# A change to a kernel

A Trainium2 kernel in raw Bass. Each change is traced through the code before it is run; then its result is given, and at the end why.

## The inputs

From the reference program:

~~~python
D_MODEL = 1024
BATCH = 1
SEQ = 256
DEPTH = 2
DEC_BATCH = 8
DEC_SEQ = 1
PAST_LEN = 1024
PAGE_SIZE = 128
N_MIXERS = 2
N_CONV_LAYERS = (DEPTH + 1) // 2
N_ATTN_LAYERS = DEPTH // 2
PLE_DIM = 256
EPS = 1e-6
D_CONV = D_MODEL
CONV_WIDTH = 31
N_HEADS = 16
QK_NOPE_DIM = 64
QK_ROPE_DIM = 32
V_HEAD_DIM = 64
Q_LORA = 384
KV_LORA = 256
ROPE_THETA = 10000.0
ATTN_SCALE = 1.0 / math.sqrt(QK_NOPE_DIM + QK_ROPE_DIM)
Q_BLOCK = 128
N_GROUPS = 4
EXPERTS_PER_GROUP = 8
N_EXPERTS = N_GROUPS * EXPERTS_PER_GROUP
TOP_K = 2
D_EXPERT = 256
kernel_name = "hybrid_conv_mla_hmoe_decode_step"
~~~

The reference program's inputs, by name, type and shape:

~~~text
x_prompt: float32 [1, 256, 1024]
x_sample: float32 [8, 1, 1024]
p_prompt: float32 [2, 1, 256, 256]
p_sample: float32 [2, 8, 1, 256]
state_conv: float32 [1, 8, 30, 1024]
cache_ckv: float32 [80, 1, 128, 256]
cache_kpe: float32 [80, 1, 128, 32]
page_table: int32 [8, 8]
norm_mix: float32 [2, 1024]
norm_ffn: float32 [2, 1024]
norm_final: float32 [1024]
conv_w_pw1: float32 [1, 1024, 2048]
conv_b_pw1: float32 [1, 2048]
conv_w_dw: float32 [1, 31, 1024]
conv_b_dw: float32 [1, 1024]
conv_ln_g: float32 [1, 1024]
conv_ln_b: float32 [1, 1024]
conv_w_pw2: float32 [1, 1024, 1024]
mla_w_dq: float32 [1, 1024, 384]
mla_g_q: float32 [1, 384]
mla_w_uq: float32 [1, 384, 1536]
mla_w_dkv: float32 [1, 1024, 288]
mla_g_kv: float32 [1, 256]
mla_w_uk: float32 [1, 256, 16, 64]
mla_w_uv: float32 [1, 256, 16, 64]
mla_w_o: float32 [1, 1024, 1024]
moe_w_group: float32 [2, 1024, 4]
moe_b_group: float32 [2, 4]
moe_w_expert: float32 [2, 1024, 32]
moe_b_expert: float32 [2, 32]
moe_w_gate: float32 [2, 32, 1024, 256]
moe_w_up: float32 [2, 32, 1024, 256]
moe_w_down: float32 [2, 32, 256, 1024]
ple_w_in: float32 [2, 256, 1024]
ple_g: float32 [2, 1024]
ple_w_gate: float32 [2, 1024, 1024]
~~~

## The kernel

This version passes the check below. Parts that the changes do not touch are left out, as marked.

~~~python
from contextlib import ExitStack
import numpy as np
import concourse.bass as bass
from concourse import mybir
F32 = mybir.dt.float32
I32 = mybir.dt.int32
U32 = mybir.dt.uint32
ALU = mybir.AluOpType
ACT = mybir.ActivationFunctionType
AX = mybir.AxisListType
P = 128
D = 1024
KD = D // P
TP, TS = 256, 8
T = TP + TS
TILES = [(0, 128), (128, 128), (256, TS)]
EPS = 1e-6
CW = 31
E, G, EG = 32, 4, 8
F = 256
FK = F // P
U = 32
NSTAT = 6
NSING = E - 2
NPR = NSING // 2 + 2
NGR = (NPR + 1) // 2
DOUBLE = 8
WINDOW = [0, 1, 2, 3, -1, 4, 5, 6, 7]
NSLOTS = 2 * U * NPR
FAR = 8192.0
NWIN = 2 * T // U
PLE = 256
H, DN, DR, DV = 16, 64, 32, 64
QL, KL = 384, 256
KQ, KK = QL // P, KL // P
PAGES, PAGE = 8, 128
PAST = PAGES * PAGE
SB = 4
HP = 32
SCALE = float(1.0 / np.sqrt(DN + DR))
NEG = -1e30
BIG = 3e38
SLOT = 2048
NSLOT = 9
ARENA = 22936
C_ID, C_ONE, C_TRI, C_ROT, C_COS, C_SIN = 0, 128, 256, 384, 512, 512 + T
C_MASK = C_SIN + T
C_IOTA = C_MASK + 384
C_GRP = C_IOTA + P
C_LATE = C_GRP + E
C_LAST = C_LATE + E
C_ROW = C_LAST + E
C_NEW = C_ROW + NGR
C_BAT = C_NEW + TS
C_EYE = C_BAT + TS // SB
C_ALL = C_EYE + 32
VEC = [("norm_mix", 2 * KD), ("norm_ffn", 2 * KD), ("ple_g", 2 * KD), ("norm_final", KD), ("conv_ln_g", KD),
       ("conv_ln_b", KD), ("conv_b_dw", KD), ("conv_b_pw1", 2 * KD), ("mla_g_q", KQ), ("mla_g_kv", KK)]
VCOL, NVEC = {}, 0
for _name, _n in VEC:
    VCOL[_name] = NVEC
    NVEC += _n
NQ, CG = 4, 32
TQ = (CW + NQ - 1) // NQ
# ... lines 65 to 71 stand in the diff
UNIT_A, UNIT_B, UNIT_C = (9, 10, 11), (14, 15, 12), (16, 17, 13)
HOME = []
for _l in range(2):
    _r = RINGS[_l]
    _u = [_r[0], UNIT_C, _r[1], UNIT_A, UNIT_B, _r[2]]
    _u += [(_r[0], _r[1], UNIT_A, UNIT_B, _r[2])[x % 5] for x in range(E - NSTAT)]
    HOME.append({e: _u[i] for i, e in enumerate(ORDER)})
RING_FIRST = [(0, 0), (0, 1), (0, 2), (2, 0)]
BESIDE = [(3, 0), (3, 1), (3, 2), (4, 2)]
BEHIND_MEANS = [(1, 2), (1, 0), (1, 1)]
RING_NEXT = [(2, 1), (2, 2), (5, 0), (5, 1)]
IN_NORMS = [(4, 0), (4, 1)]
RING_LAST = [(5, 2)]
MOE_STATIC = RING_FIRST + BESIDE + BEHIND_MEANS + RING_NEXT + IN_NORMS + RING_LAST
MOE_LATE = [(e, c) for e in (NSTAT, NSTAT + 1) for c in range(3)]
for _i in range(NSTAT + 2, E, 2):
    _a, _b = ORDER[_i:_i + 2]
    MOE_LATE += [(_a, 0), (_a, 1), (_b, 0), (_b, 1), (_a, 2), (_b, 2)]
def pair_of(e):
    if e >= NSING:
        return DOUBLE + e - NSING
    return e // 2 if e < 2 * DOUBLE else e // 2 + 2
def experts_of(q):
    if q in (DOUBLE, DOUBLE + 1):
        return q - DOUBLE + NSING, q - DOUBLE + NSING
    if q > DOUBLE:
        q -= 2
    return 2 * q, 2 * q + 1
G_PW1, G_PW2, G_PIN0, G_PG0 = 0, 8, 12, 13
G_DQ = G_PG0 + 4
G_DKV, G_UQ, G_UK, G_UV, G_WO = G_DQ + 2, G_DQ + 4, G_DQ + 7, G_DQ + 8, G_DQ + 9
G_PIN1 = G_WO + 4
G_PG1 = G_PIN1 + 1
NPIECE = G_PG1 + 4
G_PIN, G_PG = [G_PIN0, G_PIN1], [G_PG0, G_PG1]
def moe_pieces(l):
    return [(l, e, c) for e, c in MOE_STATIC + MOE_LATE]
PLACE, LOADS, BEFORE = {}, {}, {}
for _g in range(NPIECE):
    PLACE[_g] = (_g + (0 if _g < G_PG0 else 3 if _g < G_PG1 else 6)) % NSLOT
for _l in range(2):
    for _p in moe_pieces(_l):
        PLACE[_p] = HOME[_l][_p[1]][_p[2]]
_last, _times = {}, {}
for _p in [*range(G_PG0), *moe_pieces(0), *range(G_PG0, G_PG1), *moe_pieces(1), *range(G_PG1, NPIECE)]:
    _at = PLACE[_p]
    BEFORE[_p] = _last.get(_at)
    _last[_at] = _p
    _times[_at] = _times.get(_at, 0) + 1
    LOADS[_p] = 16 * _times[_at]
PIN_EARLY = 5
PIN_FIRST = [(5, 6, 7), (0, 1, 2)]
PIN_LAST = [(), (3, 4, 5, 6, 7)]
ADDED = {"n1": (0, KD - 3), "n3": (KD - 3, KD - 2), "n4": (2 * KD - 5, KD - 3), "n6": (3 * KD - 8, KD - 2)}
LG = 64
NORMS = []
SQ = {}
_n = 0
for _name, _c in [("n0", 8), ("ln", 8), ("n1", 8), ("n2", 8), ("n3", 8), ("q", KQ), ("kv", KK), ("n4", 8), ("n5", 8),
                  ("n6", 8)]:
    NORMS.append(_name if _name != 'ln' else 'lnv')
    SQ[_name] = _n
    _n += _c
def constants():
# ... lines 136 to 145 left out
    pos = np.concatenate([np.arange(TP), np.full(TS, PAST)]).astype(np.float32)
# ... lines 147 to 159 left out
    c[:, C_NEW:C_BAT] = np.arange(TS) % SB == i[:, None] // HP
    c[:, C_BAT:C_EYE] = np.arange(TS // SB) == i[:, None] // SB
    c[:, C_EYE:] = np.arange(CG) == i[:, None] % CG
    return c
def build(nc, a, out):
    NPOOL = a["cache_ckv"].shape[0]
    with ExitStack() as ctx:
        def sb(name, shape, dt=F32):
            return ctx.enter_context(nc.sbuf_tensor(name, shape, dt))
        def sem(name):
            return ctx.enter_context(nc.semaphore(name))
# ... lines 171 to 180 left out
        pages = sb("pages", [1, TS * PAGES], I32)
        arena = sb("arena", [P, ARENA])
        bank = [ctx.enter_context(nc.psum_tensor(f"bank{i}", [P, 512], F32)) for i in range(8)]
        def place(at, *shape):
            n = int(np.prod(shape))
            v = arena[:, at:at + n]
            if len(shape) == 2:
                v = v.rearrange("p (a b) -> p a b", a=shape[0])
            elif len(shape) == 3:
                v = v.rearrange("p (a b c) -> p a b c", a=shape[0], b=shape[1])
            return v, at + n
        uT, q = place(0, KD, UW)
        zT, q = place(q, KD, T)
        stT, q = place(q, KD, TS, CW)
        sgu, q = place(q, 4, T)
        uraw, q = place(q, 2, T)
        ctmp, q = place(q, TS, CW)
# ... lines 198 to 207 left out
        S, q = place(q, 2, 3, P)
# ... lines 209 to 252 left out
        qsT, q = place(q, KD + 3, TS)
        qpeS, q = place(q, 4, TS)
        oT, q = place(q, KD, T)
        wukT = oT.rearrange("p a b -> p (a b)")[:, 0:KD * KL].rearrange("p (a b) -> p a b", a=KD)
        ckvT, q = place(q, KK, T)
        kpeT, q = place(q, T)
        ckR, q = place(q, KL)
        qlat, q = place(q, KK, TS, HP)
        olat, q = place(q, KK, H, TS)
        qps, q = place(q, TS, HP)
# ... lines 263 to 270 left out
        page0, q = place(q, PAGES, 2 * KL)
        KPT, q = place(q, PAST)
        PTs, q = place(q, PAGES, P)
        qpr, q3 = place(q, 4, T)
        pp, q2 = place(q, PAST + 1)
        pnew, q2 = place(q2, TS)
# ... lines 277 to 280 left out
        orows = rstd[:, 0:KL]
# ... lines 282 to 291 left out
        PTn = PTn[0:TS, :]
        assert q <= ARENA, q
        page1 = xn_sq[:].rearrange("p a b c -> p (a b c)")[:, 0:PAGES * 2 * KL].rearrange("p (g f) -> p g f", g=PAGES)
        def halves(i):
            g = {2: (G_UQ, G_UQ + 1), 3: (G_UQ + 2, G_DKV + 1), 4: (G_DQ, G_DQ + 1)}[i]
            return [ring[:, PLACE[x], :].rearrange("p (g f) -> p g f", g=PAGES // 2) for x in g]
        CKX = [[x[:, 0:PAGES // 2], x[:, PAGES // 2:PAGES]] for x in (page0, page1)] + [halves(2), halves(3)]
        CKX += [halves(4)] + CKX[1:SB]
        CKT = [[x[:, :, KL:2 * KL].rearrange("p g (k t) -> p g k t", k=KK) for x in y] for y in CKX]
        ident = cst[:, C_ID:C_ID + P]
        ones = cst[:, C_ONE:C_ONE + P]
        tri = cst[:, C_TRI:C_TRI + P]
        full = [sem(f"bank_full{i}") for i in range(8)]
        free = [sem(f"bank_free{i}") for i in range(8)]
        w_in = [sem(f"w_in{i}") for i in range(NSLOT + 9)]
        s_cst, s_x, s_vec, s_dw, s_st, s_p, s_wr, s_pg = (sem("in_" + n) for n in
                                                         ("cst", "x", "vec", "dw", "st", "p", "wr", "pages"))
        s_tab = sem("in_tables")
        s_wq = sem("in_taps_by_block")
        s_uk = sem("in_ukT")
        s_sq = sem("squares")
        s_xn = sem("xn_chunks")
        s_acc = sem("squares_added")
        s_rs = sem("roots")
        s_inv = sem("inverse_roots")
        s_dve = sem("dve_steps")
        s_pl = sem("pool_steps")
        s_zc = sem("centred_chunks")
        s_zn = sem("normed_chunks")
        s_zs = sem("silu_chunks")
        s_zero = sem("pads_zeroed")
        s_dg = sem("tap_diagonals")
        s_sgu = sem("gating_sigmoids")
        s_glu = sem("gated_chunks")
        s_u4 = [sem(f"shifted{i}") for i in range(2)]
        s_u4p = sem("shifted_by_pool")
        s_ex = sem("router_exp")
        s_pre = sem("router_diffs")
        s_hot = sem("pair_masks")
        s_w = sem("pair_gates")
        s_slot = sem("pair_slots")
        s_S = sem("selection")
        s_xz = sem("last_tile_zeroed")
        s_perm = sem("expert_order")
        s_dgn = sem("row_diagonals")
        s_ga = [sem(f"gathered{i}") for i in range(2)]
        s_xe = [sem(f"group_in{i}") for i in range(2)]
        s_gu = sem("gate_up_done")
        s_sg = sem("silu_done")
        s_hid = sem("hidden_done")
        s_tr = sem("hidden_turned")
        s_ht = sem("hidden_T_in")
        s_dn = sem("down_done")
        s_out = sem("pair_out")
        s_gate = sem("group_gates")
        s_gt = sem("gate_halves")
        s_cb = sem("combined")
        s_add = sem("added_to_h")
        s_ple = sem("h_embedded")
        s_gb = sem("gates_done")
        x_ids, x_w, x_code, x_diag, x_bc, x_S, x_ga, x_xe, x_gu, x_sg, x_hid, x_tr, x_ht, x_dn, x_out, x_gate, x_cb, x_add, \
            x_next = ([sem(f"x{i}_{n}") for i in range(2)] for n in
                      ("ids", "w", "code", "diag", "spread", "sel", "gathered", "in", "gu", "silu", "hid", "tr", "ht", "down",
                       "out", "gate", "combined", "added", "next"))
        s_cq, s_ck, s_kpe, s_qp = (sem("mla_" + n) for n in ("cq", "ckv", "kpe", "qpe"))
# ... lines 357 to 362 stand in the diff
        t_ng, t_pe, t_pn, t_or = (sem("sam_" + n) for n in ("max", "exp", "new_p", "rows"))
        s_done = sem("stores")
        s_y = sem("y_stored")
        taken, used, turn = {}, [0] * 8, [0]
        def open_bank(pe, key):
            b = turn[0] % 8
            turn[0] += 1
            taken[key] = (b, used[b])
            if used[b]:
                pe.wait_ge(free[b], used[b])
            used[b] += 1
            return bank[b]
        def is_full(key):
            return full[taken[key][0]]
        def arrive(eng, key):
            b, u = taken[key]
            eng.wait_ge(full[b], u + 1)
            return bank[b]
        def is_free(key):
            return free[taken[key][0]]
        def freed(eng, key):
            b, u = taken[key]
            eng.wait_ge(free[b], u + 1)
        def slot(g):
            i = PLACE[g]
            if i < NSLOT:
                return ring[:, i, :]
            return aside[:, i - NSLOT, :] if i < 14 else aside_x[:, i - 14, :] if i < 16 else in_turn[:, i - 16, :]
        def landed(eng, g):
            eng.wait_ge(w_in[PLACE[g]], LOADS[g])
        def expert_gu(l, e):
            i = PLACE[l, e, 0]
            if i < NSLOT:
                return ring[:, i:i + 2, :]
            return aside[:, 0:2, :] if i < 14 else aside_x if i < 16 else in_turn
        def expert_down(l, e):
            return slot((l, e, 2))
        def expert_landed(eng, l, e, c):
            landed(eng, (l, e, c))
        def cols_of(j):
            return min(P, NSLOTS - P * j)
        CBANK = (6, 7, 0, 1)
        every = [(b, r) for b in range(NQ) for r in range(NQ)]
        def copies(eng, p):
            if p < PAIRS - 1:
                return {"sp": every[:8], "act": every[8:], "pool": []}[eng]
            return {"sp": every[:6], "act": every[6:11], "pool": every[11:]}[eng]
        def by_queue(p):
            return 16 * (len(copies("sp", p)) + len(copies("act", p)))
        def copied(eng, p):
            eng.wait_ge(s_u4[p % 2], sum(by_queue(x) for x in range(p % 2, p + 1, 2)))
            if copies("pool", p):
                eng.wait_ge(s_u4p, 16 * len(copies("pool", p)))
        def shift_blocks(eng, name, p):
            eng.wait_ge(s_glu, 2 * p + 2)
            if p == 0:
                eng.wait_ge(s_zero, 2)
            if p >= 2:
                arrive(eng, ("taps", 2 * (p - 2) + 1))
            for b, r in copies(name, p):
                eng.dma_start(shifted[p % 2][CG * r:CG * (r + 1), b],
                              uT[CG * b:CG * (b + 1), 2 * p:2 * p + 2, r:r + SW])\
# ... lines 425 to 429 left out
        def _(pe):
# ... lines 431 to 541 left out
            def moe(l):
# ... lines 543 to 621 left out
                def combine(j):
# ... lines 623 to 625 left out
                    at = KD * (gb + j)
                    for k in range(KD):
                        if k < 4 and j:
                            pe.wait_ge(s_add, at)
                        if k >= 4:
                            pe.wait_ge(s_add, at + k - 3)
# ... lines 632 to 699 left out
            def embed(l, norm):
                key = "n2" if l == 0 else "n5"
                sums = open_bank(pe, key)
                first = open_bank(pe, ("pg", l, 0))
                landed(pe, G_PG[l])
                for k in range(KD):
# ... lines 706 to 708 left out
                    if k == KD - 1:
                        t.then_inc(is_full(("pg", l, 0)), 1)
# ... lines 711 to 713 left out
                for m in range(1, KD):
# ... lines 715 to 717 left out
                    chunk(("pg", l, m), KD, lambda k: w[:, k, (m % 2) * P:(m % 2 + 1) * P], lambda k: xnT[:, k, :])
# ... lines 719 to 721 left out
            def dkv(k):
                return slot(G_DKV + k // 4)[:, 0:4 * (KL + P)].rearrange("p (k f) -> p k f", k=4)[:, k % 4, :]
# ... lines 724 to 732 left out
            chunk("kpe", KD, lambda k: dkv(k)[:, KL:KL + P], lambda k: xaT[:, k, :])
# ... lines 734 to 762 left out
            for k in range(KK):
                t = tr(ps[0:TS, k * P:(k + 1) * P], ckvT[:, k, TP:T], ident)
# ... lines 765 to 770 left out
            for c in range(KD):
                for odd in range(2):
                    r = slice(DN * odd, DN * odd + DN)
                    j, a2 = c % 4, c // 4
                    t = mm(ql[odd][32 * j:32 * j + 32, KL * a2:KL * (a2 + 1)],
# ... lines 776 to 778 left out
            def turn_queries():
                for odd in range(2):
                    freed(pe, ("ql", odd))
                for k in range(KK):
                    ps = open_bank(pe, ("qlt", k))
                    for odd in range(2):
                        for a2 in range(2):
                            t = tr(ps[:, (2 * odd + a2) * P:(2 * odd + a2 + 1) * P],
                                   qlr[:, odd, KL * a2 + k * P:KL * a2 + (k + 1) * P], ident)
# ... lines 788 to 790 left out
                if h == 0:
                    pe.wait_ge(s_keys, 1)
                if h % 2 == 0:
                    freed(pe, ("kn", h // 2))
                if h % 4 == 0:
                    pe.wait_ge(s_qp, h // 4 + 1)
                for i in range(2):
                    t = mm(ps[:, P * i:P * i + P * (i + 1)], Q[0:HK, h, i * P:(i + 1) * P],
                           K[0:HK, h // 2 % 2, h % 2, 0:(i + 1) * P], start=True, stop=True)
                t.then_inc(is_full(("sc", h)), 1)
            def turn_weights(h):
                ps = open_bank(pe, ("pt", h))
                pe.wait_ge(s_pn, h + 1)
                for k in range(3):
                    t = tr(ps[:, k * P:(k + 1) * P], pr[:, h % 3, k * P:(k + 1) * P], ident)
                t.then_inc(is_full(("pt", h)), 1)
            def values(c):
                ps = open_bank(pe, ("o", c))
                for odd in range(2):
                    freed(pe, ("pt", 2 * c + odd))
                if c == 0:
                    for i in range(2):
                        for hf in range(2):
                            freed(pe, ("V", i, hf))
                for to, i, at in ((0, 0, 0), (P, 0, P), (P, 1, 2 * P)):
                    for odd in range(2):
                        h = 2 * c + odd
                        t = mm(ps[DV * odd:DV * (odd + 1), to:to + P], V[:, i, h * DV:(h + 1) * DV],
                               PT[:, h % 3, at:at + P], start=(at < 2 * P), stop=(at != P))
                t.then_inc(is_full(("o", c)), 1)
            def sample_scores(B):
                if B == 0:
                    for k in range(KK):
                        freed(pe, ("qlt", k))
                    pe.wait_ge(s_qps, 4 * SB)
                for i in range(SB):
                    pe.wait_ge(s_ckin[SB * B + i], 16 * PAGES)
                pe.wait_ge(s_kpin, 16 * PAGES * SB * (B + 1))
                for q2 in range(3):
                    ps = open_bank(pe, ("ss", B, q2))
                    n = 512 if q2 < 2 else 1
                    for k in range(KK + 1):
                        for i in range(SB):
                            b = SB * B + i
                            if k < KK:
                                keys = CKT[b][q2][:, :, k, :] if q2 < 2 else ckvT[:, k, TP + b:TP + b + 1]
                            else:
                                keys = KPT[:, q2 * 512:(q2 + 1) * 512] if q2 < 2 else kpeT[:, TP + b:TP + b + 1]
                            t = mm(ps[HP * i:HP * (i + 1), 0:n], qlat[:, k, b, :] if k < KK else qps[:, b, :], keys,
                                   start=(k == 0), stop=(k == KK))
                    t.then_inc(is_full(("ss", B, q2)), 1)
            def sample_weights(B):
                pe.wait_ge(t_pe, B + 1)
                for hf in range(2):
                    ps = open_bank(pe, ("sp", B, hf))
                    for g in range(4):
                        t = tr(ps[:, g * P:(g + 1) * P], pp[:, (4 * hf + g) * P:(4 * hf + g + 1) * P], ident)
                    t.then_inc(is_full(("sp", B, hf)), 1)
                ps = open_bank(pe, ("sn", B))
                pe.wait_ge(t_pn, B + 1)
                tr(ps[0:TS, 0:P], pnew, ident).then_inc(is_full(("sn", B)), 1)
            def sample_values(B):
# ... lines 853 to 858 stand in the diff
                        mm(ps[HP * i:HP * (i + 1), 0:KL], PTs[:, g, HP * i:HP * (i + 1)], CKX[SB * B + i][g // 4][:, g % 4, 0:KL],
                           start=(g == 0), stop=False)
                mm(ps[:, 0:KL], PTn, ckR[0:TS, :], start=False, stop=True).then_inc(is_full(("sv", B)), 1)
            def sample_out(B):
                pe.wait_ge(t_or, B + 1)
                ps = open_bank(pe, ("st", B))
                for k in range(KK):
                    t = tr(ps[:, k * P:(k + 1) * P], orows[:, k * P:(k + 1) * P], ident)
                t.then_inc(is_full(("st", B)), 1)
            for i in range(H + 3):
                if i < H:
                    scores(i)
                if i % 2 == 1 and i // 2 + 2 < KD:
                    keys(i // 2 + 2)
                if i == 1:
                    turn_queries()
                if 2 <= i < H + 2:
                    turn_weights(i - 2)
                if i >= 4 and i % 2 == 0:
                    values(i // 2 - 2)
                for B in range(TS // SB):
                    if i in SAMPLE_AT[B]:
                        (sample_scores, sample_weights, sample_values, sample_out)[SAMPLE_AT[B].index(i)](B)
            ps = open_bank(pe, "so")
            for B in range(TS // SB):
                freed(pe, ("st", B))
            for h in range(H):
                c, r = h // 2, slice(DV * (h % 2), DV * (h % 2) + DV)
                for k in range(KK):
                    t = mm(ps[r, c * TS:(c + 1) * TS], uv[:, k, h * DV:(h + 1) * DV], olat[:, k, h, :],
                           start=(k == 0), stop=(k == KK - 1))
            t.then_inc(is_full("so"), 1)
            freed(pe, "so")
            for c in range(KD):
                freed(pe, ("o", c))
            for m in range(KD):
                g = G_WO + m // 2
                w = slot(g).rearrange("p (k f) -> p k f", k=KD)
                landed(pe, g)
                chunk(("wo", m), KD, lambda k: w[:, k, (m % 2) * P:(m % 2 + 1) * P], lambda k: oT[:, k, :])
                if 0 < m < KD - 1:
                    logits(1, 4, m - 1)
            router_tail(1, 4)
            moe(1)
            embed(1, 5)
            last_sum("n6")
        v, s = nc.vector, nc.scalar
        def vcol(name, k):
            return vt[:, VCOL[name] + k:VCOL[name] + k + 1]
        @block.vector
        def _(dve):
            steps = [0]
            def step(ins):
                steps[0] += 1
                ins.then_inc(s_dve, 1)
                dve.wait_ge(s_dve, steps[0])
            def inverse_root(key, n):
                ps = arrive(dve, key)
                v.tensor_scalar(rstd[:], ps[:, 0:T], 1.0 / n, EPS, ALU.mult, ALU.add).then_inc(is_free(key), 1)
                dve.wait_ge(s_rs, NORMS.index(key) + 1)
                v.reciprocal(rstd[:], rstd[:]).then_inc(s_inv, 1)
                dve.wait_ge(s_inv, NORMS.index(key) + 1)
# ... lines 921 to 930 left out
            def add_square(key, k):
                at = ADDED[key][0]
                dve.wait_ge(s_sq, SQ[key] + k + 1)
                if k > 1:
                    dve.wait_ge(s_acc, at + k - 1)
# ... lines 936 to 943 left out
            def inverse_columns(l):
                key = ("sums", l)
                at = NORMS.index("n1" if l == 0 else "n4") + 1
# ... lines 947 to 950 left out
                step(v.reduce_sum(rcol[0:TS, 2:3], x[0:TS, 2:3, :], AX.X))
                v.tensor_scalar(rcol[:], rcol[:], 1.0 / D, EPS, ALU.mult, ALU.add).then_inc(is_free(key), 1)
                dve.wait_ge(s_rs, at)
                v.reciprocal(rcol[:], rcol[:]).then_inc(s_inv, 1)
                dve.wait_ge(s_inv, at)
# ... lines 956 to 982 left out
            def sample_taps(c):
                step(v.tensor_tensor(ctmp, stT[:, c, :, :], tap[:, c, :].unsqueeze(1).to_broadcast([P, TS, CW]),
# ... lines 985 to 1245 left out
            def embed(l):
                name = "n3" if l == 0 else "n6"
                for m in range(KD + 1):
                    if m < KD:
                        key = ("pg", l, m)
# ... lines 1251 to 1288 left out
            inverse_root("kv", KL)
# ... lines 1290 to 1314 left out
            for i in range(SB):
                for g in range(4):
                    v.tensor_copy(qps[i * DR:(i + 1) * DR, i:TS:SB, g:H:4],
                                  qpeS[g * DR:(g + 1) * DR, :, i:TS:SB].rearrange("p c b -> p b c"))\
                     .then_inc(s_qps, 1)
            def queries_in():
                for k in range(KK):
                    key = ("qlt", k)
                    ps = arrive(dve, key)
                    for odd in range(2):
                        t = v.tensor_copy(qlat[:, k, :, odd:H:2],
                                          ps[:, 2 * P * odd:2 * P * (odd + 1)]
                                          .rearrange("p (c t) -> p t c", t=32)[:, 0:TS, :])
# ... lines 1328 to 1345 left out
                step(v.reciprocal(rinv[:, 2 * h:2 * h + 2], esum[:, 2 * h:2 * h + 2]))
                v.tensor_scalar(pr[:, h % 3, 0:P], pr[:, h % 3, 0:P], rinv[:, 2 * h:2 * h + 1], None, ALU.mult)
                v.tensor_scalar(pr[:, h % 3, P:384], pr[:, h % 3, P:384], rinv[:, 2 * h + 1:2 * h + 2], None,
                                ALU.mult).then_inc(s_pn, 1)
            def head_out(c):
                ps = arrive(dve, ("o", c))
                v.tensor_copy(oT[:, c, 0:TP], ps[:, 0:TP]).then_inc(is_free(("o", c)), 1)
            def sample_max(B):
                for q2 in range(3):
                    n = 512 if q2 < 2 else 1
                    ps = arrive(dve, ("ss", B, q2))
                    if B:
                        dve.wait_ge(t_pe, B)
                    t = v.tensor_reduce(sstat[:, B, q2:q2 + 1], ps[:, 0:n], AX.X, ALU.max, negate=True)
                step(t)
                step(v.tensor_reduce(sstat[:, B, 3:4], sstat[:, B, 0:3], AX.X, ALU.min))
                v.tensor_scalar(sstat[:, B, 3:4], sstat[:, B, 3:4], SCALE, None, ALU.mult).then_inc(t_ng, 1)
            def sample_new(B):
                dve.wait_ge(t_pe, B + 1)
                v.tensor_scalar(pnew, cst[:, C_NEW:C_NEW + TS], pp[:, PAST:PAST + 1], None, ALU.mult)\
                 .then_inc(t_pn, 1)
                step(v.reduce_sum(sstat[:, B, 7:8], sstat[:, B, 4:7], AX.X))
                step(v.reciprocal(sstat[:, B, 7:8], sstat[:, B, 7:8]))
            def sample_turned(B):
                for hf in range(2):
                    key = ("sp", B, hf)
                    ps = arrive(dve, key)
                    v.tensor_copy(PTs[:, 4 * hf:4 * hf + 4, :], ps[:, :].rearrange("p (g h) -> p g h", g=4))\
                     .then_inc(is_free(key), 1)
                key = ("sn", B)
                ps = arrive(dve, key)
                v.tensor_scalar(PTn, ps[0:TS, 0:P], cst[0:TS, C_BAT + B:C_BAT + B + 1], None, ALU.mult)\
                 .then_inc(is_free(key), 1)
            def sample_rows(B):
                ps = arrive(dve, ("sv", B))
                if B:
                    arrive(dve, ("st", B - 1))
                v.tensor_scalar(orows, ps[:, 0:KL], sstat[:, B, 7:8], None, ALU.mult).then_inc(t_or, 1)
                dve.wait_ge(t_or, B + 1)
                t = v.tensor_copy(sstat[:, B, 0:1], sstat[:, B, 7:8])
                t.then_inc(is_free(("sv", B)), 1)
            def sample_latent(B):
                ps = arrive(dve, ("st", B))
                src = ps[:, 0:KK * P].rearrange("p (k i h) -> p k h i", k=KK, i=SB)
                for k in range(KK):
                    t = v.tensor_copy(olat[:, k, :, SB * B:SB * (B + 1)], src[:, k, 0:H, :])
                t.then_inc(is_free(("st", B)), 1)
            for i in range(H + 2):
                if i < H:
                    head_max(i)
                if 1 <= i <= H:
                    head_norm(i - 1)
                if i == 1:
                    queries_in()
                if i >= 5 and i % 2 == 1:
                    head_out((i - 5) // 2)
                for B in range(TS // SB):
                    if i == SAMPLE_AT[B][1]:
                        sample_new(B)
                    if i - 1 in SAMPLE_AT[B]:
                        (sample_max, sample_turned, sample_rows, sample_latent)[SAMPLE_AT[B].index(i - 1)](B)
            for c in range(KD):
                if (H + 1 - 5) // 2 < c:
                    head_out(c)
            sample_latent(1)
            ps = arrive(dve, "so")
            v.tensor_copy(oT[:, :, TP:T], ps[:, 0:KD * TS].rearrange("p (c b) -> p c b", c=KD))\
             .then_inc(is_free("so"), 1)
            add_and_gain(("wo",), "norm_ffn", KD, "n4")
            inverse_columns(1)
            dve.wait_ge(s_done, 32 + 64)
            moe(1)
            inverse_root("n5", D)
            embed(1)
            norm("n6", "norm_final", 0)
        @block.scalar
        def _(act):
            act.dma_start(cst[:, 0:C_COS], a["constants"][:, 0:C_COS]).then_inc(s_cst, 16)
            act.wait_ge(s_x, 16)
            act.dma_start(wq, a["tapsQ"]).then_inc(s_wq, 16)
            act.dma_start(cst[:, C_COS:C_ALL], a["constants"][:, C_COS:C_ALL]).then_inc(s_tab, 16)
            act.dma_start(wdw, a["tapsT"]).then_inc(s_dw, 16)
            act.dma_start(stT, a["stateT"]).then_inc(s_st, 16)
            def squares(name, src, n, ready, at=0):
                for k in range(n):
                    ready(k)
                    s.activation(sq[:, at + k, :], src[:, k, :], ACT.Square).then_inc(s_sq, 1)
            def root(key):
                freed(act, key)
                s.activation(rstd[:], rstd[:], ACT.Sqrt).then_inc(s_rs, 1)
            def column_root(l):
                key = ("router", l)
                ps = arrive(act, key)
                s.copy(lgT, ps[0:G + E, 0:T]).then_inc(is_free(key), 1)
                freed(act, ("sums", l))
                s.activation(rcol[:], rcol[:], ACT.Sqrt).then_inc(s_rs, 1)
            def h_ready(key):
                return lambda k: freed(act, key + (k,))
            squares("n0", hT, KD, lambda k: act.wait_ge(s_x, 16))
            root("n0")
            act.wait_ge(s_vec, 16)
            def shift(p):
                shift_blocks(act, "act", p)
            for c in range(KD):
                if c == 6:
                    act.dma_start(pT[:], a["pT"]).then_inc(s_p, 16)
                    act.dma_start(wr[:], a["w_router"]).then_inc(s_wr, 16)
                    act.dma_start(br[:], a["b_router"]).then_inc(s_wr, 16)
                if c and c % 2 == 0:
                    shift(c // 2 - 1)
                freed(act, ("pw1", 1, c))
                s.activation(sgu[:, c % 4, :], sgu[:, c % 4, :], ACT.Sigmoid, bias=vcol("conv_b_pw1", KD + c))\
                 .then_inc(s_sgu, 1)
            shift(PAIRS - 1)
            squares("ln", zT, KD, lambda k: act.wait_ge(s_zc, k + 1))
            root("lnv")
            for k in range(KD):
                act.wait_ge(s_zn, k + 1)
                s.activation(zT[:, k, :], zT[:, k, :], ACT.Silu, bias=vcol("conv_ln_b", k),
                             scale=vcol("conv_ln_g", k)).then_inc(s_zs, 1)
            def pin_in(l, m):
                key = ("pin", l, m)
                ps = arrive(act, key)
                s.copy(pinT[:, m, :], ps[:, 0:T]).then_inc(is_free(key), 1)
            for m in range(PIN_EARLY):
                pin_in(0, m)
            squares("n1", hT, KD, h_ready(("pw2",)))
            column_root(0)
            def moe(l):
                ex = rt["ex"]
# ... lines 1476 to 1559 left out
            def embed(l):
                for m in range(KD + 1):
                    if m < KD:
                        freed(act, ("pg", l, m))
# ... lines 1564 to 1572 left out
            squares("kv", kvr, KK, lambda k: freed(act, ("kv", k)), at=KQ)
# ... lines 1574 to 1595 left out
            s.copy(ckR[0:TS, :], ps[0:TS, 0:KL]).then_inc(is_free("ckr"), 1)
# ... lines 1597 to 1614 left out
            def sample_exp(B):
                act.wait_ge(t_ng, B + 1)
                if B:
                    arrive(act, ("sp", B - 1, 1))
                    arrive(act, ("sn", B - 1))
                for q2 in range(3):
                    n = 512 if q2 < 2 else 1
                    ps = bank[taken[("ss", B, q2)][0]]
                    s.activation(pp[:, 512 * q2:512 * q2 + n], ps[:, 0:n], ACT.Exp, bias=sstat[:, B, 3:4], scale=SCALE,
                                 accum_out=sstat[:, B, 4 + q2:5 + q2]).then_inc(is_free(("ss", B, q2)), 1)
                for q2 in range(3):
                    freed(act, ("ss", B, q2))
                s.copy(spent[:, B:B + 1], sstat[:, B, 4:5]).then_inc(t_pe, 1)
            for i in range(H + 2):
# ... lines 1629 to 1634 left out
                for B in range(TS // SB):
                    if i == SAMPLE_AT[B][0] + 1:
# ... lines 1637 to 1643 left out
        def expert_weights(l, e, c):
            w = a[("moe_w_gate", "moe_w_up", "moe_w_down")[c]][l][bass.ds(e, 1)]
# ... lines 1646 to 1649 left out
        def _(pool):
# ... lines 1651 to 1674 left out
            def moe(l):
# ... lines 1676 to 1679 left out
                with pool.If(pool.value_load(mostI[0:1, 0:1], min_val=0, max_val=NSLOTS) > 0):
                    pool.wait_ge(s_dn, NPR * (l + 1) - 1)
                    pool.wait_ge(x_ids[l], 1)
                    with pool.Fori(0, NWIN) as w:
                        e = pool.value_load(windowsI[0:1, bass.ds(w, 1)], min_val=0, max_val=E - 1)
# ... lines 1685 to 1689 left out
            def page_numbers(B):
                return [[pool.value_load(pages[0:1, b * PAGES + n:b * PAGES + n + 1], min_val=0, max_val=NPOOL - 1)
                         for n in range(PAGES)] for b in range(SB * B, SB * (B + 1))]
            def load_kpe(numbers):
                for i in range(SB):
                    for n in range(PAGES):
                        pool.dma_start(KPT[DR * i:DR * (i + 1), n * PAGE:(n + 1) * PAGE],
                                       a["cache_kpeT"][bass.ds(numbers[i][n], 1)].rearrange("o p f -> p (o f)"))\
                            .then_inc(s_kpin, 16)
            moe(0)
            pool.wait_ge(s_pg, 16)
            numbers = page_numbers(0)
            pool.wait_ge(s_add, KD * NGR)
            pool.dma_start(wukT, a["ukT"]).then_inc(s_uk, 16)
            arrive(pool, "kpe")
            g.memset(qlat, 0.0).then_inc(s_qz, 1)
            g.memset(qps, 0.0).then_inc(s_qz, 1)
            g.memset(qsT[:, KD:KD + 3, :], 0.0).then_inc(s_qz, 1)
            load_kpe(numbers)
            numbers = page_numbers(1)
            pool.wait_ge(s_ck, KK)
            pool.dma_start(out["ckv_p"], ckvT[:, :, 0:TP]).then_inc(s_done, 16)
            pool.dma_start(out["ckv_s"], ckvT[:, :, TP:T]).then_inc(s_done, 16)
            pool.wait_ge(s_kpe, 1)
            pool.dma_start(out["kpe_p"], kpeT[0:DR, 0:TP]).then_inc(s_done, 16)
            pool.dma_start(out["kpe_s"], kpeT[0:DR, TP:T]).then_inc(s_done, 16)
            arrive(pool, ("ss", 0, 1))
            load_kpe(numbers)
            moe(1)
        @block.sync
        def _(sp):
            last = {}
            for c in range(KD):
                last[G_PW1 + c] = ("pw1", c % 2, 2 * (c // 2) + 1)
            for i in range(4):
                last[G_PW2 + i] = ("pw2", 2 * i + 1)
                last[G_WO + i] = ("wo", 2 * i + 1)
                for l in range(2):
                    last[G_PG[l] + i] = ("pg", l, 2 * i + 1)
            for l in range(2):
                last[G_PIN[l]] = ("pin", l, KD - 1)
            for i in range(2):
                last[G_DQ + i] = ("sv", 1)
                last[G_DKV + i] = "kpe" if i == 0 else ("sv", 1)
            for k in range(KQ):
                last[G_UQ + k] = ("sv", 1)
            last[G_UK] = ("kn", KD - 1)
            last[G_UV] = "so"
            def used_up(g):
                g = BEFORE[g]
                if g is None:
                    return
                if g in last:
                    b, u = taken[last[g]]
                    sp.wait_ge(full[b], u + 1)
                else:
                    l, e, c = g
                    sp.wait_ge(s_gu if c < 2 else s_dn, NPR * l + pair_of(e) + 1)
            def fill(g):
                used_up(g)
                sp.dma_start(slot(g), a["stream"][g]).then_inc(w_in[PLACE[g]], 16)
            def page_numbers(b):
# ... lines 1752 to 1764 stand in the diff
                d = slot(p) if c < 2 else slot(p).rearrange("p (k f) -> p k f", k=FK)
                sp.dma_start(d, expert_weights(l, number, c)).then_inc(w_in[PLACE[p]], 16)
            def expert_stream(l):
                for e, c in RING_FIRST:
                    load_expert(l, e, c, e)
                arrive(sp, ("taps", KD - 1) if l == 0 else ("wo", 0))
                for e, c in BESIDE:
                    load_expert(l, e, c, e)
                if l == 0:
                    sp.wait_ge(s_zc, KD)
                else:
                    sp.wait_ge(s_done, 32 + 64)
                for e, c in BEHIND_MEANS + RING_NEXT:
                    load_expert(l, e, c, e)
                arrive(sp, ("row", l, 2, 1))
                for e, c in IN_NORMS + RING_LAST:
                    load_expert(l, e, c, e)
                sp.wait_ge(s_perm, l + 1)
                number = {}
                for e, c in MOE_LATE:
                    if e not in number:
                        number[e] = sp.value_load(permI[0:1, e:e + 1], min_val=0, max_val=E - 1)
                    load_expert(l, e, c, number[e])
            sp.dma_start(vt[:], a["vectors"]).then_inc(s_vec, 16)
            sp.dma_start(hT[:], a["xT"]).then_inc(s_x, 16)
            for g in range(NSLOT):
                fill(g)
            for p in range(PAIRS):
                shift_blocks(sp, "sp", p)
                for g in range(NSLOT + 2 * p, min(NSLOT + 2 * p + 2, G_PG0)):
                    fill(g)
            copied(sp, PAIRS - 1)
            expert_stream(0)
            for g in range(G_PG0, G_UQ + 1):
                fill(g)
            sp.wait_ge(s_pg, 16)
            numbers = [page_numbers(i) for i in range(SB)]
            for g in [*range(G_UQ + 1, G_WO), G_WO + 2]:
# ... lines 1803 to 1813 stand in the diff
            for g in range(G_PG1, NPIECE):
                fill(g)
            for k in (0, KD // 2):
                sp.wait_ge(s_xn, 6 * KD + k + KD // 2)
                sp.dma_start(out["y"][:, k:k + KD // 2], xnT[:, k:k + KD // 2, :]).then_inc(s_y, 16)
            sp.wait_ge(s_y, 32)
            sp.wait_ge(s_done, 16 * 6)
def packed(x):
    def chunks(w):
        w = w.reshape(-1, P, *w.shape[1:])
        return np.swapaxes(w, 0, 1)
    def piece(w):
        w = chunks(w).reshape(P, -1)
        return np.concatenate([w, np.zeros((P, SLOT - w.shape[1]), w.dtype)], 1)
    b = {}
    b["xT"] = chunks(np.concatenate([x["x_prompt"][0], x["x_sample"][:, 0]], 0).T)
    p = np.concatenate([x["p_prompt"][:, 0], x["p_sample"][:, :, 0]], 1)
    b["pT"] = np.swapaxes(np.stack([chunks(p[l].T) for l in range(2)]), 0, 1)
    b["vectors"] = np.concatenate([x[n].reshape(-1, P) for n, _ in VEC], 0).T
    b["tapsT"] = x["conv_w_dw"].reshape(CW * KD, P).T
    w = np.concatenate([x["conv_w_dw"][0], np.zeros((NQ * TQ - CW, D), np.float32)])
    w = w.reshape(TQ, NQ, KD, P // CG, CG).transpose(1, 4, 2, 3, 0)
    b["tapsQ"] = w.reshape(P, KD * NQ * TQ)
    st = np.transpose(x["state_conv"][0], (2, 0, 1))
    b["stateT"] = chunks(np.concatenate([st, np.zeros((D, TS, 1), st.dtype)], 2))
    wr = np.concatenate([x["moe_w_group"], x["moe_w_expert"]], 2)
    b["w_router"] = np.swapaxes(np.stack([chunks(wr[l]) for l in range(2)]), 0, 1)
    br = np.concatenate([x["moe_b_group"], x["moe_b_expert"]], 1)
    b["b_router"] = np.broadcast_to(br[None], (P, 2, G + E))
    b["page_table"] = x["page_table"].reshape(1, -1)
    ckv = x["cache_ckv"][:, 0]
    ckvT = np.swapaxes(np.swapaxes(ckv, 1, 2).reshape(-1, KK, P, PAGE), 1, 2).reshape(-1, P, KK * PAGE)
    b["cache_ckv"] = np.concatenate([ckv, ckvT], 2)
    b["cache_kpeT"] = np.swapaxes(x["cache_kpe"][:, 0], 1, 2)
    b["ukT"] = chunks(np.transpose(x["mla_w_uk"][0], (1, 2, 0)).reshape(H * DN, KL))
    s = []
    for i in range(4):
        for kind in range(2):
            s.append(x["conv_w_pw1"][0][:, (4 * kind + i) * 256:(4 * kind + i + 1) * 256])
    s += [x["conv_w_pw2"][0][:, i * 256:(i + 1) * 256] for i in range(4)]
    def gate(l):
        return [x["ple_w_gate"][l][:, i * 256:(i + 1) * 256] for i in range(4)]
    s += [x["ple_w_in"][0]] + gate(0)
    s += [x["mla_w_dq"][0][512 * i:512 * (i + 1)] for i in range(2)]
    dkv = x["mla_w_dkv"][0]
    dkv = np.concatenate([dkv[:, 0:KL]] + [dkv[:, KL:]] * (P // DR), 1)
    s += [dkv[512 * i:512 * (i + 1)] for i in range(2)]
    uq = x["mla_w_uq"][0].reshape(QL, H, DN + DR)
    uq = np.concatenate([uq[:, :, 0:DN].reshape(QL, -1), uq[:, :, DN:].reshape(QL, -1)], 1)
    s += [uq[P * k:P * (k + 1)] for k in range(KQ)]
    s += [x["mla_w_uk"][0].reshape(KL, H * DN), x["mla_w_uv"][0].reshape(KL, H * DV)]
    s += [x["mla_w_o"][0][:, i * 256:(i + 1) * 256] for i in range(4)]
    s += [x["ple_w_in"][1]] + gate(1)
    b["stream"] = np.stack([piece(w) for w in s])
    for n in ("moe_w_gate", "moe_w_up", "moe_w_down"):
        b[n] = x[n]
    b["constants"] = constants()
    return {n: np.ascontiguousarray(w) for n, w in b.items()}
_OUTS = {"y": (P, KD, T), "csp": (P, KD, CW - 1), "css": (P, KD, TS, CW),
         "ckv_p": (P, KK, TP), "kpe_p": (DR, TP), "ckv_s": (P, KK, TS), "kpe_s": (DR, TS)}
def kernel(**inputs):
    import concourse.bacc as bacc
# ... lines 1876 to 1890 left out
~~~

## The check

Each version is built for the chip and then run in the instruction-level simulator with its race detector on. The run must end, and the outputs must be finite and agree with the reference within bounds. A version can fail by a data race, a semaphore race, a deadlock, NaN or inf, wrong values, a read of memory that it has not written, or a refusal by the build. The simulator fills memory that was never written with NaN and refuses most reads of bytes that still belong to an earlier tile.

## Change 1, to the kernel above

~~~diff
--- before.py
+++ after.py
@@ -65,7 +65,7 @@
 UW = 288
 SW = (TQ - 1) * NQ + TP
 PAIRS = KD // 2
-SAMPLE_AT = [[1, 3, 5, 7], [12, 14, 16, 18]]
+SAMPLE_AT = [[1, 3, 5, 7], [9, 11, 14, 16]]
 HK = DN + DR
 ORDER = [*range(2 * DOUBLE), NSING, NSING + 1, *range(2 * DOUBLE, NSING)]
 RINGS = [[(4, 5, 6), (7, 8, 0), (1, 2, 3)], [(7, 8, 0), (1, 2, 3), (4, 5, 6)]]
@@ -357,6 +357,7 @@
         s_qps = sem("mla_qpe_samples")
         s_ng, s_pe, s_pn = (sem("att_" + n) for n in ("max", "exp", "p"))
         s_ckin = [sem(f"cache{i}") for i in range(TS)]
+        s_rowin = [sem(f"cache_rows{i}") for i in range(SB + 1, TS)]
         s_keys = sem("key_rope_rows")
         s_kpin = sem("cache_kpe")
         s_qz = sem("queries_padded")
@@ -853,6 +854,9 @@
                 for hf in range(2):
                     freed(pe, ("sp", B, hf))
                 freed(pe, ("sn", B))
+                if B:
+                    for x in s_rowin:
+                        pe.wait_ge(x, 16 * PAGES)
                 ps = open_bank(pe, ("sv", B))
                 for g in range(PAGES):
                     for i in range(SB):
@@ -1752,13 +1756,16 @@
                 return [sp.value_load(pages[0:1, b * PAGES + n:b * PAGES + n + 1], min_val=0, max_val=NPOOL - 1)
                         for n in range(PAGES)]
             def load_cache(b, pg):
-                if b > SB:
-                    arrive(sp, ("sv", b // SB - 1))
-                elif 2 <= b < SB:
+                if 2 <= b < SB:
                     arrive(sp, ("qn", KD - 1))
                 for n in range(PAGES):
                     sp.dma_start(CKX[b][n // 4][:, n % 4, :], a["cache_ckv"][bass.ds(pg[n], 1)].rearrange("o p f -> p (o f)"))\
                         .then_inc(s_ckin[b], 16)
+            def load_half(b, pg, at, done):
+                for n in range(PAGES):
+                    sp.dma_start(CKX[b][n // 4][:, n % 4, at:at + KL],
+                                 a["cache_ckv"][bass.ds(pg[n], 1), :, at:at + KL].rearrange("o p f -> p (o f)"))\
+                        .then_inc(done, 16)
             def load_expert(l, e, c, number):
                 p = (l, e, c)
                 used_up(p)
@@ -1803,11 +1810,17 @@
                 fill(g)
             arrive(sp, "kpe")
             arrive(sp, "kv")
-            for B in range(TS // SB):
-                for i in range(SB):
-                    load_cache(SB * B + i, numbers[i])
-                if B == 0:
-                    numbers = [page_numbers(SB + i) for i in range(SB)]
+            load_cache(0, numbers[0])
+            load_cache(1, numbers[1])
+            numbers = numbers[2:4] + [page_numbers(SB + i) for i in range(SB)]
+            for b in range(2, SB + 1):
+                load_cache(b, numbers[b - 2])
+            arrive(sp, ("ss", 0, 1))
+            for b in range(SB + 1, TS):
+                load_half(b, numbers[b - 2], KL, s_ckin[b])
+            arrive(sp, ("sv", 0))
+            for b in range(SB + 1, TS):
+                load_half(b, numbers[b - 2], 0, s_rowin[b - SB - 1])
             for g in (G_WO, G_WO + 1, G_WO + 3, G_PIN1):
                 fill(g)
             expert_stream(1)
~~~

### Trace

1. Hunks in order.
 - `SAMPLE_AT[1]` goes from `[12, 14, 16, 18]` to `[9, 11, 14, 16]`. This moves the second group's scores, weights, values and out on PE, with the matching DVE and ACT steps, and so shifts the bank turns.
 - `s_rowin`: three new semaphores, for b = 5, 6, 7.
 - `sample_values(1)` waits for each of them at 16*8 = 128.
 - `load_cache` loses its `("sv", 0)` wait for b > 4. `load_half` is new and writes columns `at:at+KL` of the eight pages of one sample.
 - The sync loop is reordered: full loads for b = 0..4, key halves of 5..7 after `("ss", 0, 1)`, row halves after `("sv", 0)`.

2. Which memory do samples 5..7 reuse? `CKX += [halves(4)] + CKX[1:SB]` gives b=4 its own pair (`G_DQ` slots), b=5 page1, b=6 halves(2), b=7 halves(3). Their former tenants are b = 1, 2, 3. `CKT` views columns `KL:2*KL`, which are read only by `sample_scores` for `q2 < 2`. The last such read in group 0 is in q2=1, whose final matmul increments `is_full(("ss", 0, 1))`. The q2=2 pass reads `ckvT` and `kpeT`. PE matmuls complete in program order by the Trainium skill's TensorE page, so `arrive(sp, ("ss", 0, 1))` covers the key halves.

3. Row halves: `sample_values(0)` reads `CKX[i][g // 4][:, g % 4, 0:KL]`, columns 0..255, disjoint from the key halves landing meanwhile at 256..511. The rows are overwritten only after `arrive(sp, ("sv", 0))`, the last matmul of that group. This closes too.

4. Semaphore counts. For b=5, `load_half(..., KL, s_ckin[5])` issues 8 DMAs of 16, so 128, and `sample_scores(1)` waits for `16 * PAGES` = 128. For rows, `s_rowin[b - SB - 1]` gives indices 0, 1, 2, each reaching 128 against a wait of 128. b=4 uses a full load on `s_ckin[4]`, so its rows are covered by the scores wait. Each wait asks for the full total, which is what the DMA page requires.

5. Page numbers. After `numbers = numbers[2:4] + [4 lists]`, index 0 is b=2, 1 is b=3, 2 is b=4 and 5 is b=7; `numbers[b - 2]` is right for each. Live values rise from 32 to 48 on sync. No printed line or page gives the register limit, so this remains a small unquantified risk.

6. Could the earlier schedule hang? PE i=9 runs `sample_scores(1)` and needs the key halves (sync waits only for ss(0,1), issued by PE at i=1) and `s_kpin` at 16*8*8 = 1024 from the second pool load, also behind ss(0,1). DVE takes `sample_max(1)` at i=10 and ACT `sample_exp(1)` at i=10. DVE `sample_new(1)` is at i=11, PE weights at i=11, DVE `sample_turned(1)` at i=12. PE values at i=14 needs rows gated by sv(0), issued at PE i=5. No cycle appears in the printed lines.

7. The rest of DVE's schedule: `for i in range(H + 2)` runs i = 0..17 and dispatches when `i - 1 in SAMPLE_AT[B]`. In the old list, 18 was never equal to i-1 (at most 16), so `sample_latent(1)` was reached only through the explicit call after the loop. In the new list:
 - i=15: i-1 = 14, index 2, `sample_rows(1)`.
 - i=17: i-1 = 16, index 3, `sample_latent(1)`.
 After the loop come `head_out(7)` (since (17-5)//2 = 6 < 7) and then the unchanged `sample_latent(1)`. No hunk removes that line. The function therefore runs twice.

8. What does the second run do? It passes `arrive(dve, ("st", 1))` at once, copies the PSUM bank into `olat[:, k, :, 4:8]` again for k = 0, 1, and increments `is_free(("st", 1))` a second time. Is PE held off `olat` until then? PE, after its loop, does:
 - `freed(pe, ("st", B))` for B = 0, 1, which waits for u+1. The first run's increment at DVE i=17 already meets it.
 - then matmuls with `olat[:, k, h, :]` as moving operand.
 Nothing there waits for the second run.

9. Does another wait order them by accident? Banks opened by PE from i=14 on: sc14, pt12, o5, sv1 (i=14); sc15, pt13 (i=15); pt14, o6, st1 (i=16); pt15 (i=17); o7 (i=18); then "so". Eight turns before "so" is sv1, freed by `sample_rows(1)` at DVE i=15. So `open_bank(pe, "so")` does not wait for the second latent copy. PE's `freed(pe, ("o", c))` comes only after the "so" matmuls. On DVE, `head_out(7)` waits for o7 full, so the second copies start just as PE moves from o7 to "so". They write the bytes that PE is reading, and no semaphore orders the pair in either direction. The rewritten values are equal, but the accesses are still an unordered write and read, which the detector reports.

10. PSUM side of the second run: is the st1 bank already retaken while DVE reads it? Later tenants come with the wo chunks, behind `freed(pe, "so")`. That needs DVE's copy of "so", issued after the second latent. That read itself is protected.

11. The extra increment has consequences later. `free[b]` of the st1 bank is one ahead from there on, so a later `freed` or `open_bank` on it can pass before the real release. For example, ACT squares or PE reuse gated by that bank can run one tenant early. These are further races or ambiguous waits, after the `olat` one.

12. Ranking. The cache split itself is consistent. The moved schedule makes `sample_latent(1)` run twice; its second write of `olat` overlaps PE's "so" reads first, and the surplus free count follows. The forecast is a data race on `olat`, with a semaphore-type report as the nearest alternative.

Verdict before the run: it fails with a data race (chance of passing: 4 in 100).

### Result

The version failed with a data race.

~~~text
RaceCondition: Single-core race (core 0)
WRITE(arena) without proper synchronization with prior op READ(arena) which is PE instruction #2045, but this WRITE is only synchronized with PE instructions through #2044.
Prior Instruction I-2961 :  PE Matmult wait:S[bank_free3]>=21 out=[dt.float32@bank6_set:[[512, 64], [1, 8]]] in=[dt.float32@arena_set+7888:[[22936, 128], [1, 8]], dt.float32@ring_set+2048:[[18432, 128], [1, 64]]] start_tensor_calc=True stop_tensor_calc=False tile_size=(128, 64) tile_position=(0, 0) 
Current Instruction I-6051 : DVE TensorCopy wait:S[bank_full3]>=21 out=[dt.float32@arena_set+7892:[[22936, 128], [8, 16], [1, 4]]] in=[dt.float32@bank3_set:[[512, 128], [1, 16], [32, 4]]] 
~~~

## Trying a fix

Steps 7 to 9 found this. `sample_latent(1)` after the loop is the `TensorCopy` from `bank3_set` (`bank_full3` 21) to `arena_set+7892`. PE #2045 reads `olat` from 7888 once `bank_free3` reaches 21, which the first run supplies. One release is needed: the loop's, so the trailing call must go.

~~~diff
--- before.py
+++ after.py
@@ -1412,5 +1412,4 @@
                 if (H + 1 - 5) // 2 < c:
                     head_out(c)
-            sample_latent(1)
             ps = arrive(dve, "so")
             v.tensor_copy(oT[:, :, TP:T], ps[:, 0:KD * TS].rearrange("p (c b) -> p c b", c=KD))\
~~~

With 16 in `SAMPLE_AT[1]`, DVE still runs `sample_latent(1)` once, at i = 17. Its last copy then gives the only release of `("st", 1)`, so PE's "so" matmuls follow both writes of `olat`, and the bank's free count is exact again for the later tenants. The repair adds no wait. What remains is a second fault behind the first, in the sections after attention that this run may not have reached, or in left-out lines; the printed waits there look complete. Chance of passing: 92 in 100.

The patched version passed the check.

The simulator run bears out the cause and the forecast; the patched version was not run on a chip. The patch cures the fault: `sample_latent(1)` now runs once, with one write of its columns and one release. It adds no wait and gives up neither the earlier schedule nor the split loads. Another place, untried, is the last entry of `SAMPLE_AT[1]`: 17 would leave the work to the trailing call.

## Why change 1 failed

The deciding rule is in the code and the message: a read must be ordered before a later write of the same bytes, even when the write stores equal values. In the starting kernel the one call stood after the loop, and its release was the one that PE's `freed(pe, ("st", B))` awaited, so the write came before the read.

A chip could be harmed. The second copy writes equal values, but its extra `is_free` leaves this bank's count one ahead. A later `open_bank` wait can then pass while the previous tenant is still being read. The Trainium skill's PSUM page says a TensorE write meeting an engine's read in one bank and quadrant raises `PSUM_COLLISION` and corrupts reads. That consequence was not run.

The trace in hindsight. Steps 7 to 9 decided it, and they hold. The bank order recounts correctly, with sv1 eight turns before "so".

Step 6 is false where it says "sync waits only for ss(0,1)". Before the key halves, SP also passes `arrive(sp, "kpe")`, `arrive(sp, "kv")` and, through `load_cache` for b = 2 and 3, `arrive(sp, ("qn", KD - 1))`. The pass of the patched version settles that these make no deadlock.

The pass also settles, for the build and the simulator, the split cache loads and step 5's doubt over 48 live page values. Step 11's surplus free count is real in the failing version, though the early reuse that it allows was never seen in a run. Steps 5 and 6 leaned on unseen lines or limits.

To carry over. When a schedule table is moved earlier, rerun every loop that dispatches from it and look for a hand-written tail call that stood in for an entry the loop used to miss. Count how often each step and its semaphore increment now runs.
